# A change to a kernel

A Trainium2 kernel in Tile. Each change is traced through the code before it is run; then its result is given, and at the end why.

## The inputs

From the reference program:

~~~python
D_MODEL = 1024
BATCH = 1
SEQ = 2048
DEPTH = 1
HEAD_DIM = 64
A_HEADS = 6
A_WIDTH = A_HEADS * HEAD_DIM
GMLP_CHUNK = 128
POOL_WINDOWS = (2, 4, 8, 16)
B_GROUPS = len(POOL_WINDOWS)
B_GROUP_DIM = 64
B_WIDTH = B_GROUPS * B_GROUP_DIM
DILATED_CONFIGS = ((128, 1), (512, 4), (2048, 16))
C_HEADS_PER_GROUP = 2
C_GROUPS = len(DILATED_CONFIGS)
C_HEADS = C_GROUPS * C_HEADS_PER_GROUP
C_WIDTH = C_HEADS * HEAD_DIM
C_OUT_WIDTH = C_HEADS_PER_GROUP * HEAD_DIM
MIX_WIDTH = A_WIDTH + B_WIDTH + C_WIDTH
IN_WIDTH = 2 * A_WIDTH + B_WIDTH + 3 * C_WIDTH
OUT_WIDTH = A_WIDTH + B_WIDTH + C_OUT_WIDTH
N_BUCKETS = 32
MAX_DISTANCE = 1024
MEM_LEN = 256
X_HEADS = 4
X_HEAD_DIM = D_MODEL // X_HEADS
D_FF = 128 * ((8 * D_MODEL // 3 + 127) // 128)
CONV_WIDTH = 3
EPS = 1e-6
NEG_INF = -1e30
kernel_name = "hybrid_gmlp_pool_dilated_encoder"
~~~

The reference program's inputs, by name, type and shape:

~~~text
x: float32 [1, 2048, 1024]
mem: float32 [1, 256, 1024]
rel_table: float32 [32, 6]
mem_norm_g: float32 [1024]
norm_mix_g: float32 [1, 1024]
w_in: float32 [1, 1024, 2176]
b_in: float32 [1, 2176]
gmlp_v_g: float32 [1, 6, 64]
gmlp_w_s: float32 [1, 6, 128, 128]
gmlp_b_s: float32 [1, 6, 128]
pool_w: float32 [1, 4, 64, 64]
pool_b: float32 [1, 4, 64]
pool_scale: float32 [1, 256]
w_out: float32 [1, 768, 1024]
b_out: float32 [1, 1024]
norm_mem_g: float32 [1, 1024]
xattn_w_q: float32 [1, 1024, 1024]
xattn_w_kv: float32 [1, 1024, 2048]
xattn_w_o: float32 [1, 1024, 1024]
xattn_b_o: float32 [1, 1024]
norm_ffn_g: float32 [1, 1024]
ffn_w_up: float32 [1, 1024, 5632]
ffn_b_up: float32 [1, 5632]
ffn_conv_w: float32 [1, 3, 5632]
ffn_conv_b: float32 [1, 5632]
ffn_w_down: float32 [1, 2816, 1024]
ffn_b_down: float32 [1, 1024]
final_norm_g: float32 [1024]
~~~

## The kernel

This version passes the check below. Parts that the changes do not touch are left out, as marked.

~~~python
import math
from contextlib import ExitStack
import numpy as np
import concourse.bass as bass
import concourse.tile as tile
from concourse import mybir
from concourse.masks import make_identity
F32 = mybir.dt.float32
F32R = mybir.dt.float32r
I32 = mybir.dt.int32
AF = mybir.ActivationFunctionType
ALU = mybir.AluOpType
AX = mybir.AxisListType
PSUM = bass.MemoryType.PSUM
DRAM = bass.MemoryType.DRAM
P = 128
S = 2048
D = 1024
KD = D // P
NS = S // P
FF = 2816
NF = FF // P
EPS = 1e-6
class Ctx:
# ... lines 25 to 29 left out
    def rsqrt(self, pool, ss, n, width, tag):
        nc = self.nc
        v = pool.tile([P, n], F32, name="rs_v", tag="rs_v" + tag)
        y = pool.tile([P, n], F32, name="rs_y", tag="rs_y" + tag)
        c = pool.tile([P, n], F32, name="rs_c", tag="rs_c" + tag)
        nc.vector.tensor_scalar(v, ss, 1.0 / width, EPS, op0=ALU.mult, op1=ALU.add)
        nc.vector.tensor_scalar(y.bitcast(I32), v.bitcast(I32), 1, None, op0=ALU.arith_shift_right)
        nc.vector.tensor_scalar(y.bitcast(I32), y.bitcast(I32), -1, 0x5F3759DF, op0=ALU.mult, op1=ALU.add)
        for _ in range(3):
            nc.vector.tensor_tensor(c, y, y, op=ALU.mult)
            nc.vector.scalar_tensor_tensor(c, c, -0.5, v, op0=ALU.mult, op1=ALU.mult)
            nc.vector.scalar_tensor_tensor(y, c, 1.5, y, op0=ALU.add, op1=ALU.mult)
        return y
    def split_w(self, pool, src, hi_tag, name, n, hi_eng="pool", lo_eng="dve"):
        nc = self.nc
        hi = pool.tile([P, n], F32R, name=name + "h", tag=hi_tag + "h")
        lo = pool.tile([P, n], F32R, name=name + "l", tag=hi_tag + "l")
        if hi_eng == "pool":
            nc.gpsimd.tensor_scalar(hi, src, 1.0, 1.0, op0=ALU.mult, op1=ALU.mult)
        else:
            nc.scalar.activation(hi, src, AF.Copy)
        eng = nc.vector if lo_eng == "dve" else nc.gpsimd
        eng.tensor_tensor(lo, src, hi.bitcast(F32), op=ALU.subtract)
        return hi, lo
    def mm3(self, out, a, b, start, stop):
        mm = self.nc.tensor.matmul
        mm(out, a[0], b[0], start=start, stop=False)
        mm(out, a[0], b[1], start=False, stop=False)
        mm(out, a[1], b[0], start=False, stop=stop)
    def norm_rows(self, xts, sq, small, width, tag):
        nc = self.nc
        n = len(xts)
        ss = small.tile([P, n], F32, name="ss", tag="ss" + tag)
        for j, xt in enumerate(xts):
            nc.scalar.activation(sq(), xt, AF.Square, accum_out=ss[:, j:j + 1])
        r = self.rsqrt(small, ss, n, width, tag)
        for j, xt in enumerate(xts):
            nc.gpsimd.tensor_scalar(xt, xt, r[:, j:j + 1], 1.0, op0=ALU.mult, op1=ALU.mult)
    def transpose_split(self, xts, widths, g, psum, ptag, hi, lo):
        nc = self.nc
        tot = sum(widths)
        for k in range(KD):
            pt = psum.tile([P, 512], F32, name="pt", tag=ptag)
            for j, xt in enumerate(xts):
                nc.tensor.transpose(pt[:, j * P:(j + 1) * P], xt[:, k * P:(k + 1) * P], self.ident)
            nc.scalar.activation(hi[:, k, :tot], pt[:, :tot], AF.Copy, scale=g[:, k:k + 1])
            nc.vector.scalar_tensor_tensor(lo[:, k, :tot], pt[:, :tot], g[:, k:k + 1],
                                           hi[:, k, :tot].bitcast(F32), op0=ALU.mult, op1=ALU.subtract)
def ffn(cx, x2, w_up, b_up, conv, w_down, b_down, gn, g_fin, out):
    tc, nc = cx.tc, cx.nc
    H = S // 2
# ... lines 81 to 97 stand in the diff
        gk = one.tile([P, KD], F32, name="gk")
# ... lines 99 to 109 stand in the diff
                xt = stp.tile([P, D], F32, name="st", tag="st")
                nc.sync.dma_start(xt, x2[s * P:(s + 1) * P])
                xts.append(xt)
            m = len(xts)
            ss = sm.tile([P, 2, 4], F32, name="ss", tag="ss")
            for j, xt in enumerate(xts):
                for i in range(2):
                    nc.scalar.activation(tp.tile([P, 512], F32, name="sq", tag="t"), xt[:, i * 512:(i + 1) * 512],
                                         AF.Square, accum_out=ss[:, i, j:j + 1])
            st_ = sm.tile([P, 4], F32, name="st_", tag="st_")
            nc.vector.tensor_tensor(st_[:, :m], ss[:, 0, :m], ss[:, 1, :m], op=ALU.add)
# ... lines 121 to 131 stand in the diff
                nc.scalar.activation(hi[:, k, :n], sl, AF.Copy, scale=gk[:, k:k + 1])
                nc.vector.scalar_tensor_tensor(lo[:, k, :n], sl, gk[:, k:k + 1], hi[:, k, :n].bitcast(F32),
                                               op0=ALU.mult, op1=ALU.subtract)
            return hi, lo
        def up_tile(half, f, hts):
            wh, wl = load_w(wup, "wu", w_up[f])
            u = up.tile([P, H + 4], F32, name="u", tag="u")
            if half == 0:
                nc.gpsimd.memset(u[:, 0:1], 0.0)
            else:
                nc.gpsimd.tensor_copy(u[:, 0:3], carry[:, f, 0:3])
                nc.gpsimd.memset(u[:, H + 1:H + 2], 0.0)
            pos = 1 if half == 0 else 3
            for (c0, n), (hh, hl) in zip(cols[half], hts):
                pu = psu.tile([P, 512], F32, name="pu", tag="pu")
                for k in range(KD):
                    a = (wh[:, k * P:(k + 1) * P], wl[:, k * P:(k + 1) * P])
                    cx.mm3(pu[:, :n], a, (hh[:, k, :n], hl[:, k, :n]), k == 0, k == KD - 1)
                nc.scalar.activation(u[:, pos:pos + n], pu[:, :n], AF.Identity, bias=vec[:, 0, f:f + 1])
                pos += n
            if half == 0:
# ... lines 153 to 163 left out
        def act_tile(half, f, hts):
            gt = up_tile(half, f, hts)
            for t in gt:
                nc.scalar.activation(t, t, AF.Silu)
            vt = up_tile(half, f + NF, hts)
            ah = actp.tile([P, H], F32R, name="ah", tag="ah")
            al = actp.tile([P, H], F32R, name="al", tag="al")
            for i in range(2):
                sl = slice(i * 512, (i + 1) * 512)
                nc.vector.tensor_tensor(gt[i], gt[i], vt[i], op=ALU.mult)
                nc.scalar.activation(ah[:, sl], gt[i], AF.Copy)
                nc.vector.tensor_tensor(al[:, sl], gt[i], ah[:, sl].bitcast(F32), op=ALU.subtract)
            return ah, al
        def down(acc, acts, wds):
            for s in range(8):
                for d in range(2):
                    pd = psd.tile([P, 512], F32, name="pd", tag="pd")
                    for i, (a, w) in enumerate(zip(acts, wds)):
                        sl = slice(s * P, (s + 1) * P)
                        dl = slice(d * 512, (d + 1) * 512)
# ... lines 184 to 211 stand in the diff
                                         AF.Square, accum_out=ss[:, i:i + 1])
                nc.vector.tensor_tensor(ss[:, 2:3], ss[:, 0:1], ss[:, 1:2], op=ALU.add)
# ... lines 214 to 220 stand in the diff
    with ExitStack() as es:
        pool = lambda name, bufs, **k: es.enter_context(tc.tile_pool(name=name, bufs=bufs, **k))
        one = pool("a_one", 1)
        hp = pool("a_h", 2)
# ... lines 225 to 268 stand in the diff
            for k in range(KD):
                sl = slice(k * P, (k + 1) * P)
                cx.mm3(pz, (wh[:, sl], wl[:, sl]), (ht[0][:, k], ht[1][:, k]), k == 0, k == KD - 1)
            z = evp.tile([P, 512], F32, name="zt", tag="zt")
            nc.scalar.activation(z, pz, AF.Identity, bias=bt[:, b:b + 1])
            nc.scalar.dma_start(zt[b, :, c * 512:(c + 1) * 512], z)
        def za(c, ht):
            u = vp.tile([P, 4, AH, 64], F32, name="u", tag="u")
            v = vp.tile([P, 4, AH, 64], F32, name="v", tag="v")
            for j in range(4):
                for i, t in ((1, v), (0, u)):
                    pz = ps.tile([P, 512], F32, name="pz", tag="pz")
                    for k in range(KD):
                        sl = slice(j * P, (j + 1) * P)
                        cx.mm3(pz[:, :AW], (ht[0][:, k, sl], ht[1][:, k, sl]),
                               tuple(w[:, k % 2, :] for w in wa[i][k // 2]), k == 0, k == KD - 1)
                    tj = t[:, j].rearrange("p h e -> p (h e)")
                    nc.vector.tensor_tensor(tj, pz[:, :AW], ba[:, i * AW:(i + 1) * AW], op=ALU.add)
                    nc.scalar.activation(tj, tj, AF.Gelu_apprx_tanh)
            sq = vp.tile([P, 4, AH, 64], F32, name="vsq", tag="vl")
            nc.gpsimd.tensor_tensor(sq, v, v, op=ALU.mult)
            ss = sm.tile([P, 4, AH], F32, name="vss", tag="vss")
# ... lines 291 to 293 left out
            nc.vector.tensor_tensor(v, v, r4.unsqueeze(3).to_broadcast([P, 4, AH, 64]), op=ALU.mult)
            nc.gpsimd.tensor_tensor(v, v, vg.rearrange("p (h e) -> p h e", h=AH).unsqueeze(1)
                                    .to_broadcast([P, 4, AH, 64]), op=ALU.mult)
            vh = vp.tile([P, 4, AH, 64], F32R, name="vh", tag="vh")
            vl = vp.tile([P, 4, AH, 64], F32R, name="vl", tag="vl")
            nc.scalar.activation(vh, v, AF.Copy)
            nc.vector.tensor_tensor(vl, v, vh.bitcast(F32), op=ALU.subtract)
            return u, vh, vl
        def gate(c, u, vh, vl):
            for h in range(AH):
                pg = pst.tile([P, 512], F32, name="pt", tag="pt")
                p4 = pg[:, :256].rearrange("p (n e) -> p n e", n=4)
                sl = slice(h * P, (h + 1) * P)
                cx.mm3(p4, (ws[0][:, sl], ws[1][:, sl]), (vh[:, :, h], vl[:, :, h]), True, True)
                nc.vector.scalar_tensor_tensor(u[:, :, h], p4, bs[:, h:h + 1], u[:, :, h], op0=ALU.add, op1=ALU.mult)
            for i in range(3):
                pt = pst.tile([P, 512], F32, name="pt", tag="pt")
                for j in range(4):
                    uj = u[:, j].rearrange("p h e -> p (h e)")
                    nc.tensor.transpose(pt[:, j * P:(j + 1) * P], uj[:, i * P:(i + 1) * P], cx.ident)
# ... lines 314 to 327 stand in the diff
        nc.sync.dma_start(vg, v_g.to_broadcast([P, AW]))
# ... lines 329 to 334 stand in the diff
            for b in range(11):
                t_block(c, b, ht)
                if b == 1 and c < 3:
# ... lines 338 to 369 stand in the diff
        pool = lambda name, bufs, **k: es.enter_context(tc.tile_pool(name=name, bufs=bufs, **k))
        one = pool("m_one", 1)
# ... lines 372 to 382 stand in the diff
        psp = pool("m_psp", 2, space=PSUM)
        pso = pool("m_pso", 2, space=PSUM)
        psk = pool("m_psk", 2, space=PSUM)
        BW = 2560
        og = {g: dr.tile([S, 132], F32, name=f"og{g}") for g in (1, 2)}
        def group(g):
            d = DIL[g]
            L = S // d
            pad = 0 if d == 16 else 64
            LP = L + 2 * pad
            nkt = 1 if d == 16 else 2
            W = nkt * P
            nt = LP // P
            nb = L // P
            def stage(b, pd, dup):
                t = big.tile([P, BW], F32, name="big", tag="big")
                n = (L + 2 * pd) * d
                if pd:
                    nc.gpsimd.memset(t[:, :pd * d], 0.0)
                    nc.gpsimd.memset(t[:, n - pd * d:n], 0.0)
# ... lines 403 to 408 left out
            q, kh, kl = [], [], []
            for a in range(2):
                s = stage(5 + g, pad, a)
                h = qk.tile([P, d, LP], F32R, name=f"kh{a}", tag=f"kh{a}")
                lo = qk.tile([P, d, LP], F32R, name=f"kl{a}", tag=f"kl{a}")
# ... lines 414 to 427 left out
            for i0 in range(0, n, 4):
# ... lines 429 to 433 left out
                nc.scalar.activation(vh[:, i0:i0 + m], pt[:, :m], AF.Copy)
                nc.vector.tensor_tensor(vl[:, i0:i0 + m], pt[:, :m], vh[:, i0:i0 + m].bitcast(F32), op=ALU.subtract)
            mid = qk.tile([P, 2, 256], F32, name="mid", tag="mid")
            for a in range(2):
                off = 192 - pad
                src = tt[g, a, off:off + P * (WB - 1)].rearrange("(q w) -> q w", w=WB - 1)
                nc.sync.dma_start(mid[:, a, :W], src[:, :W])
            masks = [mid, mid, mid]
            if pad:
                for i, sl in ((0, slice(0, 64)), (2, slice(192, 256))):
                    m = qk.tile([P, 2, 256], F32, name=f"mk{i}", tag=f"mk{i}")
                    nc.gpsimd.tensor_copy(m, mid)
                    nc.gpsimd.memset(m[:, :, sl], -1e30)
                    masks[i] = m
            def block(r, b, oe):
                mk = masks[0 if b == 0 else 2 if b == nb - 1 else 1]
                pl = psl.tile([P, 2, 256], F32, name="pl", tag="pl")
                qs = slice(b * P, (b + 1) * P)
                ks = slice(b * P, b * P + W)
# ... lines 453 to 465 stand in the diff
                    for t in range(nkt):
                        nc.tensor.transpose(pt[:, a * nkt + t], lg[:, a, t * P:(t + 1) * P], cx.ident)
                n2 = 2 * nkt
                ph = wk.tile([P, 4, P], F32R, name="ph", tag="ph")
                pl_ = wk.tile([P, 4, P], F32R, name="pl_", tag="pl_")
                nc.scalar.activation(ph[:, :n2], pt[:, :n2], AF.Copy)
                nc.vector.tensor_tensor(pl_[:, :n2], pt[:, :n2], ph[:, :n2].bitcast(F32), op=ALU.subtract)
                po = pso.tile([P, P], F32, name="po", tag="po")
                for a in range(2):
                    es_ = slice(a * 64, (a + 1) * 64)
                    for t in range(nkt):
                        i = a * nkt + t
                        vi = r * nt + b + t
                        cx.mm3(po[:, es_], (ph[:, i], pl_[:, i]), (vh[:, vi, es_], vl[:, vi, es_]),
                               t == 0, t == nkt - 1)
                nc.scalar.activation(oe[:, 0:128], po, AF.Copy)
            return block
        def attention():
            for g in (2, 1):
                blk = group(g)
                d = DIL[g]
                ogv = og[g].rearrange("(l d) c -> d l c", d=d)
                for r in range(d):
                    for b in range(S // d // P):
                        oe = ox.tile([P, 132], F32, name="oe", tag="oe", bufs=4)
                        blk(r, b, oe)
                        nc.scalar.dma_start(ogv[r, b * P:(b + 1) * P, :], oe)
            blk = group(0)
            for c in range(4):
                e = [ox.tile([P, 4, 132], F32, name=f"e{g}", tag=f"e{g}", bufs=2 if g == 0 else 1) for g in range(3)]
                for g in (1, 2):
                    nc.sync.dma_start(e[g], og[g][c * 512:(c + 1) * 512, :].rearrange("(n p) c -> p n c", p=P))
# ... lines 498 to 508 stand in the diff
                    nc.vector.tensor_tensor(wd[:, g], e[g][:, :, 130:132], dm[:, g], op=ALU.mult)
                nc.vector.tensor_tensor(wd[:, 0], wd[:, 0], wd[:, 1], op=ALU.add)
                nc.vector.tensor_tensor(wd[:, 0], wd[:, 0], wd[:, 2], op=ALU.add)
                nc.vector.reciprocal(wd[:, 1], wd[:, 0])
                for g in range(3):
                    nc.vector.tensor_tensor(dm[:, g], dm[:, g], wd[:, 1], op=ALU.mult)
                y = [t[:, :, :128].rearrange("p n (a e) -> p n a e", a=2) for t in e]
                for g in range(3):
                    eng = nc.gpsimd if g == 1 else nc.vector
                    eng.tensor_tensor(y[g], y[g], dm[:, g].unsqueeze(3).to_broadcast([P, 4, 2, 64]), op=ALU.mult)
                nc.vector.tensor_tensor(y[0], y[0], y[2], op=ALU.add)
                nc.vector.tensor_tensor(y[0], y[0], y[1], op=ALU.add)
                pt = psp.tile([P, 4, P], F32, name="pt", tag="pt")
                for j in range(4):
                    nc.tensor.transpose(pt[:, j], e[0][:, j, :128], cx.ident)
                yo = wk.tile([P, 512], F32, name="yo", tag="yo", bufs=1)
                nc.scalar.activation(yo, pt.rearrange("p a e -> p (a e)"), AF.Copy)
                nc.scalar.dma_start(yt[5, :, c * 512:(c + 1) * 512], yo)
        def pooling(i):
            bw = pp.tile([P, P], F32, name="bw", tag="bw")
# ... lines 529 to 531 left out
            wh, wl = cx.split_w(pp, bw, "pw", "pw", P)
# ... lines 533 to 538 left out
            for c in range(4):
# ... lines 540 to 550 left out
                for step in range(2 + 2 * i):
                    lo, hi = ((1, 0), (1, 1), (2, 2), (4, 4))[step]
                    v0, v1 = v0 + lo, v1 - hi
                    last = step == 1 + 2 * i
# ... lines 555 to 562 left out
                if c == 0:
                    nc.vector.tensor_tensor(sv[:, 0:8], sv[:, 0:8], vec[:, 4:12], op=ALU.mult)
                if c == 3:
                    nc.vector.tensor_tensor(sv[:, 504:], sv[:, 504:], vec[:, 12:20], op=ALU.mult)
                nc.vector.scalar_tensor_tensor(sv, sv, vec[:, 2:3], z[:, M:M + 512], op0=ALU.mult, op1=ALU.subtract)
                h, l = cx.split_w(pp, sv, "pzs", "pzs", 512)
                pt = psk.tile([P, 512], F32, name="pp", tag="pk")
                cx.mm3(pt, (wh, wl), (h, l), True, True)
                yo = wk.tile([P, 512], F32, name="yp", tag="ev", bufs=2)
                nc.vector.tensor_scalar(yo, pt, vec[:, 0:1], vec[:, 1:2], op0=ALU.add, op1=ALU.mult)
                nc.scalar.dma_start(yt[3 + i, :, c0:c0 + 512], yo)
        attention()
        pooling(0)
        pooling(1)
        def load_w(src):
            t = st.tile([P, D], F32, name="st", tag="st")
            nc.sync.dma_start(t, src)
            return cx.split_w(kwp, t, "kw", "kw", D)
        gk = one.tile([P, KD], F32, name="gk")
        nc.sync.dma_start(gk, gm)
# ... lines 583 to 595 stand in the diff
        ml = kvp.tile([P, KD, 256], F32R, name="ml")
        for k in range(KD):
            pt = psk.tile([P, 512], F32, name="pt", tag="pk")
            for j, mt in enumerate(mts):
                nc.tensor.transpose(pt[:, j * P:(j + 1) * P], mt[:, k * P:(k + 1) * P], cx.ident)
            nc.scalar.activation(mh[:, k], pt[:, :256], AF.Copy, scale=gk[:, k:k + 1])
# ... lines 602 to 618 stand in the diff
                        pt = psk.tile([P, 512], F32, name="pt", tag="pk")
# ... lines 620 to 628 stand in the diff
                                                 scale=gq[:, 2 * dp + j:2 * dp + j + 1])
                        nc.scalar.dma_start(a_d[2 * dp * P:(2 * dp + 2) * P, h * 256:(h + 1) * 256]
                                            .rearrange("(a p) m -> p a m", p=P), ev)
                else:
                    for mb in range(2):
# ... lines 634 to 643 stand in the diff
                            nc.scalar.activation(evf, pt, AF.Copy)
                            r0 = h * 256 + mb * P
                            nc.scalar.dma_start(vo_d[r0:r0 + P, hs], evf)
def shape_constants():
    dl = np.arange(WB) - 192
    onehot = np.zeros((3, 32, WB), np.float32)
    for g, d in enumerate(DIL):
        rel = dl * d
        ret = (rel > 0).astype(np.int32) * 16
        n = np.abs(rel)
        large = 8 + (np.log(np.maximum(n, 1) / 8) / math.log(1024 / 8) * 8).astype(np.int32)
        b = ret + np.where(n < 8, n, np.minimum(large, 15))
        onehot[g, b, np.arange(WB)] = (np.abs(dl) <= 64)
    mrow = np.where(np.abs(dl) <= 64, 0.0, -1e30).astype(np.float32)[None]
    edge = np.ones((P, 2, 16), np.float32)
    invw = np.ones((P, 2), np.float32)
    for gi, w in enumerate((2, 4, 8, 16)):
        pos = np.arange(S)
        cnt = np.clip(pos + w // 2, 0, S) - np.clip(pos - w // 2, 0, S)
        rows = slice((gi % 2) * 64, (gi % 2) * 64 + 64)
# ... lines 664 to 667 left out
def mix_out_xattn(cx, x, yt, w_out, b_out, a_d, vo_d, b_o, x1_d, x2_d):
    tc, nc = cx.tc, cx.nc
    with ExitStack() as es:
        pool = lambda name, bufs, **k: es.enter_context(tc.tile_pool(name=name, bufs=bufs, **k))
        res = pool("c_res", 1)
        st = pool("c_st", 2)
        sm = pool("c_s", 4)
        def load_w(pl, tag, src, **k):
            t = st.tile([P, D], F32, name="st", tag="st")
            nc.sync.dma_start(t, src)
            return cx.split_w(pl, t, tag, tag, D, **k)
        with ExitStack() as ea:
# ... lines 680 to 687 left out
            for s in range(NS):
                sl = slice(s * P, (s + 1) * P)
# ... lines 690 to 695 left out
                xt = yp.tile([P, D], F32, name="xt", tag="xt")
                nc.sync.dma_start(xt, x[sl])
                nc.gpsimd.tensor_tensor(xt, xt, bo, op=ALU.add)
                for h in range(2):
                    hs = slice(h * 512, (h + 1) * 512)
                    pt = ps.tile([P, 512], F32, name="pt", tag="pt")
# ... lines 702 to 710 left out
        xp = pool("c_x", 3)
        wk = pool("c_w", 2)
        ps = pool("c_ps", 2, space=PSUM)
        pst = pool("c_pst", 2, space=PSUM)
# ... lines 715 to 717 left out
        def evac(src, hi, lo, half):
            hs = slice(4 * half, 4 * half + 4)
# ... lines 720 to 723 left out
                pt = pst.tile([P, 4, P], F32, name="pt", tag="pt")
# ... lines 725 to 728 left out
        def head(s):
            sl = slice(s * P, (s + 1) * P)
            xt = xp.tile([P, D], F32, name="x1", tag="x1")
# ... lines 732 to 735 left out
            ss = sm.tile([P, 1], F32, name="ss", tag="ss")
# ... lines 737 to 740 left out
            pl = ps.tile([P, 4, 256], F32, name="pl", tag="pl")
            plf = pl.rearrange("p h m -> p (h m)")
            for h in range(2):
                hs = slice(h * 512, (h + 1) * 512)
                for k in range(KD):
                    cx.mm3(plf[:, hs], (hh[:, k], hl[:, k]), (am[k][0][:, hs], am[k][1][:, hs]), k == 0, k == KD - 1)
            mx = sm.tile([P, 4], F32, name="mx", tag="mx")
            for h in range(2):
                nc.vector.tensor_reduce(mx[:, 2 * h:2 * h + 2], pl[:, 2 * h:2 * h + 2], axis=AX.X, op=ALU.max)
            nm = sm.tile([P, 4], F32, name="nm", tag="nm")
            nc.vector.tensor_scalar(nm, mx, r, -1.0, op0=ALU.mult, op1=ALU.mult)
            dn = sm.tile([P, 4], F32, name="dn", tag="dn")
            for h in range(4):
                nc.scalar.activation(p[:, h], pl[:, h], AF.Exp, bias=nm[:, h:h + 1], scale=r,
                                     accum_out=dn[:, h:h + 1])
            rd = sm.tile([P, 4], F32, name="rd", tag="rd")
# ... lines 757 to 761 left out
        def tail(s, xt, p):
            sl = slice(s * P, (s + 1) * P)
# ... lines 764 to 766 left out
            for h in range(2):
                hs = slice(h * 512, (h + 1) * 512)
                po = psv.tile([P, 512], F32, name="po", tag="po")
                for k in range(KD):
                    cx.mm3(po, (ph[:, k], pl_[:, k]), (vm[k][0][:, hs], vm[k][1][:, hs]), k == 0, k == KD - 1)
                nc.vector.tensor_tensor(xt[:, hs], xt[:, hs], po, op=ALU.add)
            nc.scalar.dma_start(x2_d[sl], xt)
        prev = None
        for s in range(NS):
            cur = head(s)
            if prev:
                tail(s - 1, *prev)
            prev = cur
        tail(NS - 1, *prev)
def body(tc, x, gmix, w_t, b_t, w_a, b_a, v_g, w_s, b_s, rel, oh, mrow, pw, pb, psc, edge, invw, mem, gm, w_kv, w_qt,
         w_o, gmem, w_out, b_out, b_o, w_up, b_up, conv, w_down, b_down, gffn, gfin, out):
    with tc.tile_pool(name="const", bufs=1) as const, tc.tile_pool(name="scratch", bufs=1, space=DRAM) as dr:
        cx = Ctx(tc, const)
        tt = dr.tile([3, 2, P * WB + P], F32, name="tt")
        zt = dr.tile([11, P, S], F32, name="zt")
        yt = dr.tile([6, P, S], F32, name="yt")
        a_d = dr.tile([D, D], F32, name="a_d")
# ... lines 789 to 796 stand in the diff
def _layout(i):
    col = lambda v: v.reshape(-1, P).T
    blk = lambda w: w.reshape(KD, P, -1, P).transpose(2, 1, 0, 3).reshape(-1, P, D)
    w_in, b_in = i["w_in"][0], i["b_in"][0]
    onehot, mrow, edge, invw = shape_constants()
    f = dict(
        x=i["x"][0], gmix=col(i["norm_mix_g"][0]),
        w_t=blk(w_in[:, 768:]), b_t=col(b_in[768:]),
        w_a=w_in[:, :768].reshape(KD, P, 2, 384).transpose(2, 1, 0, 3).reshape(2, P, KD * 384), b_a=b_in[None, :768],
        v_g=i["gmlp_v_g"].reshape(1, 384), w_s=i["gmlp_w_s"][0].transpose(2, 0, 1).reshape(P, 768),
        b_s=i["gmlp_b_s"][0].T,
        rel=i["rel_table"], oh=onehot, mrow=mrow,
        pw=i["pool_w"][0], pb=i["pool_b"].reshape(2, P).T, psc=i["pool_scale"].reshape(2, P).T,
        edge=edge, invw=invw,
        mem=i["mem"][0], gm=col(i["mem_norm_g"]), w_kv=blk(i["xattn_w_kv"][0]), w_qt=i["xattn_w_q"][0].T,
        w_o=i["xattn_w_o"][0], gmem=col(i["norm_mem_g"][0]),
        w_out=i["w_out"][0], b_out=i["b_out"], b_o=i["xattn_b_o"],
        w_up=blk(i["ffn_w_up"][0]), b_up=i["ffn_b_up"][0].reshape(1, 2 * NF, P).transpose(2, 0, 1),
        conv=np.concatenate([i["ffn_conv_w"][0], i["ffn_conv_b"]]).reshape(4, 2 * NF, P).transpose(2, 0, 1),
        w_down=i["ffn_w_down"][0], b_down=i["ffn_b_down"], gffn=col(i["norm_ffn_g"][0]),
# ... lines 817 to 819 left out
def kernel(**inputs):
# ... lines 821 to 824 left out
    for name, a in _layout({k: np.asarray(v) for k, v in inputs.items()}).items():
        a = np.ascontiguousarray(a)
        arrays[f"in_{name}_dram"] = a
        args.append(nc.dram_tensor(f"in_{name}_dram", a.shape, mybir.dt.from_np(a.dtype), kind="ExternalInput").ap())
    args.append(nc.dram_tensor("out_0_dram", (1, S, D), F32, kind="ExternalOutput").ap()[0])
# ... lines 830 to 833 left out
~~~

## The check

Each version is built for the chip and then run in the instruction-level simulator with its race detector on. The run must end, and the outputs must be finite and agree with the reference within bounds. A version can fail by a data race, a semaphore race, a deadlock, NaN or inf, wrong values, a read of memory that it has not written, or a refusal by the build. The simulator fills memory that was never written with NaN and refuses most reads of bytes that still belong to an earlier tile. Tile gives a tile its slot at its first write; tiles of one tag take their slots in the order in which the code first writes them, while other ready work may be reordered; a deadlock over slots is found when the kernel is built. The race detector takes semaphore waits and drains, with what follows from them, as order. Queue order serves between TensorE's matmuls and transposes, except in the row-tile case below; on another engine it does not order a compute instruction's write after an earlier compute instruction's read, whatever the distance. It also counts as data races, when nothing orders them, two engines on one PSUM bank and 32-partition quadrant, reads included; two matmuls from different row tiles of one tiling mode into one bank and quadrant; and two Pool instructions in which different Q7 cores both read or both write the same 16 partitions, the cores being counted from each operand's start partition. A wait on an engine's compute instruction covers its earlier compute instructions. Most reads of SBUF or PSUM bytes last written under another tensor's name are refused, padding included.

## Change 1, to the kernel above

~~~diff
--- before.py
+++ after.py
@@ -81,17 +81,19 @@
     with ExitStack() as es:
         pool = lambda name, bufs, **k: es.enter_context(tc.tile_pool(name=name, bufs=bufs, **k))
         one = pool("f_one", 1)
-        hp = pool("f_h", 3)
         stp = pool("f_st", 3)
         wup = pool("f_wu", 3)
+        hp = pool("f_h", 1)
         wdp = pool("f_wd", 3)
         actp = pool("f_act", 3)
         accp = pool("f_acc", 8)
         up = pool("f_u", 2)
         tp = pool("f_t", 4)
         sm = pool("f_s", 2)
-        psu = pool("f_psu", 4, space=PSUM)
-        psd = pool("f_psd", 4, space=PSUM)
+        fin = pool("f_fin", 2)
+        psu = pool("f_psu", 3, space=PSUM)
+        psd = pool("f_psd", 3, space=PSUM)
+        pst = pool("f_pst", 2, space=PSUM)
         vec = one.tile([P, 5, 2 * NF], F32, name="vec")
         nc.sync.dma_start(vec[:, 0:1], b_up)
         nc.sync.dma_start(vec[:, 1:5], conv)
@@ -99,11 +101,12 @@
         nc.sync.dma_start(gk, gn)
         carry = one.tile([P, 2 * NF, 4], F32, name="carry")
         cols = {0: [(0, 384), (384, 384), (768, 258)], 1: [(1026, 382), (1408, 384), (1792, 256)]}
+        last = [None]
         def load_w(pl, tag, src):
             st = stp.tile([P, D], F32, name="st", tag="st")
-            nc.sync.dma_start(st, src)
+            last[0] = nc.sync.dma_start(st, src)
             return cx.split_w(pl, st, tag, tag, D)
-        def prep_cols(start, n):
+        def prep_cols(i, start, n):
             s0, s1 = start // P, (start + n + P - 1) // P
             xts = []
             for s in range(s0, s1):
@@ -121,11 +124,12 @@
             r = cx.rsqrt(sm, st_[:, :m], m, D, f"{m}")
             for j, xt in enumerate(xts):
                 nc.gpsimd.tensor_scalar(xt, xt, r[:, j:j + 1], 1.0, op0=ALU.mult, op1=ALU.mult)
-            hi = hp.tile([P, KD, 384], F32R, name="hth", tag="hth")
-            lo = hp.tile([P, KD, 384], F32R, name="htl", tag="htl")
+            w = 258 if i == 2 else 384
+            hi = hp.tile([P, KD, w], F32R, name=f"hth{i}", tag=f"hth{i}")
+            lo = hp.tile([P, KD, w], F32R, name=f"htl{i}", tag=f"htl{i}")
             off = start - s0 * P
             for k in range(KD):
-                pt = psd.tile([P, 512], F32, name="pt", tag="pd")
+                pt = pst.tile([P, 512], F32, name="pt", tag="pt")
                 for j, xt in enumerate(xts):
                     nc.tensor.transpose(pt[:, j * P:(j + 1) * P], xt[:, k * P:(k + 1) * P], cx.ident)
                 sl = pt[:, off:off + n]
@@ -184,28 +188,21 @@
                         cx.mm3(pd, (a[0][:, sl], a[1][:, sl]), (w[0][:, dl], w[1][:, dl]),
                                i == 0, i == len(acts) - 1)
                     nc.vector.tensor_tensor(acc[s][:, dl], acc[s][:, dl], pd, op=ALU.add)
-        for half in range(2):
-            hts = [prep_cols(c, n) for c, n in cols[half]]
+        def load_acc(half):
+            bd = fin.tile([P, D], F32, name="bd", tag="fin")
+            nc.sync.dma_start(bd, b_down.to_broadcast([P, D]))
             acc = []
             for s in range(8):
                 a = accp.tile([P, D], F32, name="acc", tag="acc")
                 nc.sync.dma_start(a, x2[half * H + s * P:half * H + (s + 1) * P])
+                nc.gpsimd.tensor_tensor(a, a, bd, op=ALU.add)
                 acc.append(a)
-            pend = None
-            for g in range(0, NF, 2):
-                acts = [act_tile(half, g, hts)]
-                if pend:
-                    down(acc, *pend)
-                acts.append(act_tile(half, g + 1, hts))
-                pend = (acts, [load_w(wdp, "wd", w_down[f * P:(f + 1) * P]) for f in (g, g + 1)])
-            down(acc, *pend)
-            bd = stp.tile([P, D], F32, name="st", tag="st")
-            nc.sync.dma_start(bd, b_down.to_broadcast([P, D]))
-            gf = stp.tile([P, D], F32, name="st", tag="st")
+            return acc
+        def final(half, acc):
+            gf = fin.tile([P, D], F32, name="gf", tag="fin")
             nc.sync.dma_start(gf, g_fin.to_broadcast([P, D]))
             for s in range(8):
                 a = acc[s]
-                nc.gpsimd.tensor_tensor(a, a, bd, op=ALU.add)
                 ss = sm.tile([P, 4], F32, name="fs", tag="fs")
                 for i in range(2):
                     nc.scalar.activation(tp.tile([P, 512], F32, name="sq", tag="t"), a[:, i * 512:(i + 1) * 512],
@@ -214,7 +211,26 @@
                 r = cx.rsqrt(sm, ss[:, 2:3], 1, D, "f")
                 nc.vector.scalar_tensor_tensor(a, a, r, gf, op0=ALU.mult, op1=ALU.mult)
                 nc.sync.dma_start(out[half * H + s * P:half * H + (s + 1) * P], a)
-def mix_in(cx, x, gn, w_t, b_t, w_a, b_a, v_g, w_s, b_s, zt, yt):
+        hts = [prep_cols(i, c, n) for i, (c, n) in enumerate(cols[0])]
+        for half in range(2):
+            acc = None
+            pend = None
+            for g in range(0, NF, 2):
+                acts = [act_tile(half, g, hts)]
+                if acc is None:
+                    acc = load_acc(half)
+                if pend:
+                    down(acc, *pend)
+                acts.append(act_tile(half, g + 1, hts))
+                pend = (acts, [load_w(wdp, "wd", w_down[f * P:(f + 1) * P]) for f in (g, g + 1)])
+            if half == 0:
+                with tc.issue_after(last[0].ins):
+                    hts = [prep_cols(i, c, n) for i, (c, n) in enumerate(cols[1])]
+            down(acc, *pend)
+            final(half, acc)
+DIL = (1, 4, 16)
+WB = 384
+def mix_in(cx, x, gn, w_t, b_t, w_a, b_a, v_g, w_s, b_s, rel, onehot, mrow, tt, zt, yt):
     tc, nc = cx.tc, cx.nc
     AH = 6
     AW = 384
@@ -225,44 +241,53 @@
         stp = pool("a_st", 3)
         xp = pool("a_x", 4)
         wtp = pool("a_wt", 3)
-        evp = pool("a_ev", 3)
+        evp = pool("a_ev", 2)
+        sqp = pool("a_sq", 1)
         vp = pool("a_v", 1)
         sm = pool("a_s", 2)
         ps = pool("a_ps", 5, space=PSUM)
         pst = pool("a_pst", 3, space=PSUM)
+        dr = pool("a_dr", 1, space=DRAM)
         gk = one.tile([P, KD], F32, name="gk")
         nc.sync.dma_start(gk, gn)
-        def load_w(pl, tag, src, n=D):
+        def load_w(pl, tag, src, n=D, **k):
             st = stp.tile([P, D], F32, name="st", tag="st")
             nc.sync.dma_start(st[:, :n], src)
-            return cx.split_w(pl, st[:, :n], tag, tag, n)
-        def prep(c):
-            xts = []
+            return cx.split_w(pl, st[:, :n], tag, tag, n, **k)
+        def prep_load(c, j, xts):
+            xt = xp.tile([P, D], F32, name="xt", tag="xt")
+            nc.sync.dma_start(xt, x[(4 * c + j) * P:(4 * c + j + 1) * P])
+            xts.append(xt)
+        def prep_tiles():
+            return (hp.tile([P, KD, 512], F32R, name="hth", tag="hth"), hp.tile([P, KD, 512], F32R, name="htl", tag="htl"))
+        def prep_group(xts, j0, ht):
+            hi, lo = ht
+            m = len(xts)
             ss = sm.tile([P, 2, 4], F32, name="ss", tag="ss")
-            for j in range(4):
-                xt = xp.tile([P, D], F32, name="xt", tag="xt")
-                s = 4 * c + j
-                nc.sync.dma_start(xt, x[s * P:(s + 1) * P])
-                xts.append(xt)
             for j, xt in enumerate(xts):
                 for i in range(2):
-                    nc.scalar.activation(evp.tile([P, 512], F32, name="sq", tag="zt"), xt[:, i * 512:(i + 1) * 512],
+                    nc.scalar.activation(sqp.tile([P, 512], F32, name="sq", tag="sq"), xt[:, i * 512:(i + 1) * 512],
                                          AF.Square, accum_out=ss[:, i, j:j + 1])
             s4 = sm.tile([P, 4], F32, name="s4", tag="s4")
-            nc.vector.tensor_tensor(s4, ss[:, 0], ss[:, 1], op=ALU.add)
-            r = cx.rsqrt(sm, s4, 4, D, "p")
+            nc.vector.tensor_tensor(s4[:, :m], ss[:, 0, :m], ss[:, 1, :m], op=ALU.add)
+            r = cx.rsqrt(sm, s4[:, :m], m, D, "p")
             for j, xt in enumerate(xts):
                 nc.gpsimd.tensor_scalar(xt, xt, r[:, j:j + 1], 1.0, op0=ALU.mult, op1=ALU.mult)
-            hi = hp.tile([P, KD, 512], F32R, name="hth", tag="hth")
-            lo = hp.tile([P, KD, 512], F32R, name="htl", tag="htl")
+            cs = slice(j0 * P, (j0 + m) * P)
             for k in range(KD):
                 pt = pst.tile([P, 512], F32, name="pt", tag="pt")
                 for j, xt in enumerate(xts):
                     nc.tensor.transpose(pt[:, j * P:(j + 1) * P], xt[:, k * P:(k + 1) * P], cx.ident)
-                nc.scalar.activation(hi[:, k], pt, AF.Copy, scale=gk[:, k:k + 1])
-                nc.vector.scalar_tensor_tensor(lo[:, k], pt, gk[:, k:k + 1], hi[:, k].bitcast(F32),
+                nc.scalar.activation(hi[:, k, cs], pt[:, :m * P], AF.Copy, scale=gk[:, k:k + 1])
+                nc.vector.scalar_tensor_tensor(lo[:, k, cs], pt[:, :m * P], gk[:, k:k + 1], hi[:, k, cs].bitcast(F32),
                                                op0=ALU.mult, op1=ALU.subtract)
-            return hi, lo
+        def prep(c):
+            xts = []
+            for j in range(4):
+                prep_load(c, j, xts)
+            ht = prep_tiles()
+            prep_group(xts, 0, ht)
+            return ht
         def t_block(c, b, ht):
             wh, wl = load_w(wtp, "wt", w_t[b])
             pz = ps.tile([P, 512], F32, name="pz", tag="pz")
@@ -314,14 +339,27 @@
                 y = evp.tile([P, 512], F32, name="yt", tag="zt")
                 nc.scalar.activation(y, pt, AF.Copy)
                 nc.scalar.dma_start(yt[i, :, c * 512:(c + 1) * 512], y)
-        ht = prep(0)
+        ht = prep_tiles()
+        xts = []
         wa = [[], []]
-        for i in (1, 0):
-            for q in range(4):
-                wa[i].append(tuple(t.rearrange("p (k c) -> p k c", k=2)
-                                   for t in load_w(one, f"wa{i}{q}", w_a[i, :, q * 768:(q + 1) * 768], 768)))
+        def load_wa(i, q, **k):
+            wa[i].append(tuple(t.rearrange("p (k c) -> p k c", k=2)
+                               for t in load_w(one, f"wa{i}{q}", w_a[i, :, q * 768:(q + 1) * 768], 768, **k)))
+        prep_load(0, 0, xts)
+        load_wa(1, 0, hi_eng="act")
+        load_wa(1, 1, hi_eng="act")
+        prep_load(0, 1, xts)
+        prep_group(xts[:1], 0, ht)
+        load_wa(1, 2)
+        load_wa(1, 3)
         ba = one.tile([P, 2 * AW], F32, name="ba")
         nc.sync.dma_start(ba, b_a.to_broadcast([P, 2 * AW]))
+        prep_load(0, 2, xts)
+        prep_load(0, 3, xts)
+        prep_group(xts[1:2], 1, ht)
+        for q in range(4):
+            load_wa(0, q, hi_eng=("act", "pool")[q % 2])
+        prep_group(xts[2:], 2, ht)
         bt = one.tile([P, 11], F32, name="bt")
         nc.sync.dma_start(bt, b_t)
         vg = one.tile([P, AW], F32, name="vg")
@@ -329,6 +367,22 @@
         bs = one.tile([P, AH], F32, name="bs")
         nc.sync.dma_start(bs, b_s)
         ws = load_w(one, "ws", w_s, AH * P)
+        def bias_rows():
+            rt = sm.tile([32, 6], F32, name="rt", bufs=1)
+            nc.sync.dma_start(rt, rel)
+            for g in range(3):
+                oh = evp.tile([32, WB], F32, name="oh", tag="zt")
+                nc.sync.dma_start(oh, onehot[g])
+                pr = pst.tile([2, WB], F32, name="pr", tag="pt")
+                nc.tensor.matmul(pr, rt[:, 2 * g:2 * g + 2], oh, start=True, stop=True)
+                mr = evp.tile([2, WB], F32, name="mr", tag="zt")
+                nc.sync.dma_start(mr, mrow.to_broadcast([2, WB]))
+                nc.vector.tensor_tensor(mr, pr, mr, op=ALU.add)
+                rd = dr.tile([2, WB], F32, name=f"rd{g}")
+                nc.scalar.dma_start(rd, mr)
+                for a in range(2):
+                    nc.scalar.dma_start(tt[g, a, :P * WB].rearrange("(q w) -> q w", w=WB),
+                                        rd[a:a + 1, :].to_broadcast([P, WB]))
         for c in range(4):
             g = za(c, ht)
             nxt = None
@@ -338,32 +392,9 @@
                     nxt = prep(c + 1)
                 if b == 2:
                     gate(c, *g)
+                if b == 6 and c == 1:
+                    bias_rows()
             ht = nxt
-DIL = (1, 4, 16)
-WB = 384
-def bias_tiles(cx, rel, onehot, mrow, tt):
-    tc, nc = cx.tc, cx.nc
-    with ExitStack() as es:
-        p = es.enter_context(tc.tile_pool(name="b_s", bufs=1))
-        pd = es.enter_context(tc.tile_pool(name="b_d", bufs=1, space=DRAM))
-        pp = es.enter_context(tc.tile_pool(name="b_p", bufs=1, space=PSUM))
-        rt = p.tile([32, 6], F32, name="rt")
-        nc.sync.dma_start(rt, rel)
-        mr = p.tile([2, WB], F32, name="mr")
-        nc.sync.dma_start(mr, mrow.to_broadcast([2, WB]))
-        for g in range(3):
-            oh = p.tile([32, WB], F32, name="oh")
-            nc.sync.dma_start(oh, onehot[g])
-            pr = pp.tile([2, WB], F32, name="pr")
-            nc.tensor.matmul(pr, rt[:, 2 * g:2 * g + 2], oh, start=True, stop=True)
-            row = p.tile([2, WB], F32, name="row")
-            nc.vector.tensor_tensor(row, pr, mr, op=ALU.add)
-            rd = pd.tile([2, WB], F32, name=f"rd{g}")
-            nc.sync.dma_start(rd, row)
-            for a in range(2):
-                t = p.tile([P, WB], F32, name="t")
-                nc.sync.dma_start(t, rd[a:a + 1, :].to_broadcast([P, WB]))
-                nc.sync.dma_start(tt[g, a, :P * WB].rearrange("(q w) -> q w", w=WB), t)
 def mixer(cx, zt, yt, tt, pw, pb, psc, edge, invw, mem, gm, w_kv, w_qt, w_o, gx, a_d, vo_d):
     tc, nc = cx.tc, cx.nc
     with ExitStack() as es:
@@ -372,11 +403,12 @@
         big = pool("m_big", 2)
         qk = pool("m_qk", 1)
         wk = pool("m_wk", 2)
+        lgp = pool("m_lg", 3)
         ox = pool("m_ox", 1)
         sm = pool("m_sm", 4)
-        st = pool("m_st", 2)
+        st = pool("m_st", 3)
         kvp = pool("m_kv", 1)
-        kwp = pool("m_kw", 2)
+        kwp = pool("m_kw", 3)
         pp = pool("m_pp", 1)
         dr = pool("m_dr", 1, space=DRAM)
         psl = pool("m_psl", 2, space=PSUM)
@@ -453,13 +485,13 @@
                 for a in range(2):
                     nc.tensor.matmul(pl[:, a, :W], q[a][:, r, qs], kh[a][:, r, ks], start=True, stop=False)
                     nc.tensor.matmul(pl[:, a, :W], q[a][:, r, qs], kl[a][:, r, ks], start=False, stop=True)
-                lg = wk.tile([P, 2, 256], F32, name="lg", tag="lg")
-                nc.vector.tensor_tensor(lg[:, :, :W], pl[:, :, :W], mk[:, :, :W], op=ALU.add)
-                nc.vector.tensor_reduce(oe[:, 128:130], lg[:, :, :W], axis=AX.X, op=ALU.max)
-                nm = sm.tile([P, 2], F32, name="nm", tag="nm")
-                nc.vector.tensor_scalar(nm, oe[:, 128:130], -1.0, None, op0=ALU.mult)
+                lg = lgp.tile([P, 2, 256], F32, name="lg", tag="lg")
                 for a in range(2):
-                    nc.scalar.activation(lg[:, a, :W], lg[:, a, :W], AF.Exp, bias=nm[:, a:a + 1],
+                    nc.vector.tensor_tensor_reduce(out=lg[:, a, :W], in0=pl[:, a, :W], in1=mk[:, a, :W], scale=-1.0,
+                                                   scalar=3e38, op0=ALU.add, op1=ALU.min,
+                                                   accum_out=oe[:, 128 + a:129 + a])
+                for a in range(2):
+                    nc.scalar.activation(lg[:, a, :W], lg[:, a, :W], AF.Exp, scale=-1.0, bias=oe[:, 128 + a:129 + a],
                                          accum_out=oe[:, 130 + a:131 + a])
                 pt = psp.tile([P, 4, P], F32, name="pt", tag="pt")
                 for a in range(2):
@@ -498,11 +530,11 @@
                 for j in range(4):
                     blk(0, 4 * c + j, e[0][:, j])
                 mx = sm.tile([P, 4, 2], F32, name="mx", tag="mx")
-                nc.vector.tensor_tensor(mx, e[0][:, :, 128:130], e[1][:, :, 128:130], op=ALU.max)
-                nc.vector.tensor_tensor(mx, mx, e[2][:, :, 128:130], op=ALU.max)
+                nc.vector.tensor_tensor(mx, e[0][:, :, 128:130], e[1][:, :, 128:130], op=ALU.min)
+                nc.vector.tensor_tensor(mx, mx, e[2][:, :, 128:130], op=ALU.min)
                 dm = sm.tile([P, 3, 4, 2], F32, name="dm", tag="dm")
                 for g in range(3):
-                    nc.vector.tensor_tensor(dm[:, g], e[g][:, :, 128:130], mx, op=ALU.subtract)
+                    nc.vector.tensor_tensor(dm[:, g], mx, e[g][:, :, 128:130], op=ALU.subtract)
                 nc.scalar.activation(dm, dm, AF.Exp)
                 wd = sm.tile([P, 3, 4, 2], F32, name="wd", tag="wd")
                 for g in range(3):
@@ -583,13 +615,17 @@
         gq = one.tile([P, KD], F32, name="gq")
         nc.sync.dma_start(gq, gx)
         mts = []
-        ss = sm.tile([P, 2], F32, name="mss", tag="mss")
+        ss = sm.tile([P, 2, 2], F32, name="mss", tag="mss")
+        s2 = sm.tile([P, 2], F32, name="ms2", tag="ms2")
         for j in range(2):
             mt = st.tile([P, D], F32, name="st", tag="st")
             nc.sync.dma_start(mt, mem[j * P:(j + 1) * P])
-            nc.scalar.activation(kvp.tile([P, D], F32, name="sq", tag="sq"), mt, AF.Square, accum_out=ss[:, j:j + 1])
+            for i in range(2):
+                nc.scalar.activation(wk.tile([P, 512], F32, name="sq", tag="ev"), mt[:, i * 512:(i + 1) * 512], AF.Square,
+                                     accum_out=ss[:, i, j:j + 1])
             mts.append(mt)
-        rr = cx.rsqrt(sm, ss, 2, D, "m")
+        nc.vector.tensor_tensor(s2, ss[:, 0], ss[:, 1], op=ALU.add)
+        rr = cx.rsqrt(sm, s2, 2, D, "m")
         for j, mt in enumerate(mts):
             nc.gpsimd.tensor_scalar(mt, mt, rr[:, j:j + 1], 1.0, op0=ALU.mult, op1=ALU.mult)
         mh = kvp.tile([P, KD, 256], F32R, name="mh")
@@ -602,17 +638,17 @@
             nc.vector.scalar_tensor_tensor(ml[:, k], pt[:, :256], gk[:, k:k + 1], mh[:, k].bitcast(F32),
                                            op0=ALU.mult, op1=ALU.subtract)
         for kind in range(2):
-            kh = kvp.tile([P, KD, 256], F32R, name="kvh", tag="kvh")
-            kl = kvp.tile([P, KD, 256], F32R, name="kvl", tag="kvl")
-            for e in range(8):
-                wh, wl = load_w(w_kv[kind * 8 + e])
-                pt = psk.tile([P, 512], F32, name="pt", tag="pk")
-                for k in range(KD):
-                    sl = slice(k * P, (k + 1) * P)
-                    cx.mm3(pt[:, :256], (wh[:, sl], wl[:, sl]), (mh[:, k], ml[:, k]), k == 0, k == KD - 1)
-                nc.scalar.activation(kh[:, e], pt[:, :256], AF.Copy)
-                nc.vector.tensor_tensor(kl[:, e], pt[:, :256], kh[:, e].bitcast(F32), op=ALU.subtract)
             for h in range(4):
+                kh = kvp.tile([P, 2, 256], F32R, name="kvh", tag="kvh", bufs=2)
+                kl = kvp.tile([P, 2, 256], F32R, name="kvl", tag="kvl", bufs=2)
+                for e in range(2):
+                    wh, wl = load_w(w_kv[kind * 8 + 2 * h + e])
+                    pt = psk.tile([P, 512], F32, name="pt", tag="pk")
+                    for k in range(KD):
+                        sl = slice(k * P, (k + 1) * P)
+                        cx.mm3(pt[:, :256], (wh[:, sl], wl[:, sl]), (mh[:, k], ml[:, k]), k == 0, k == KD - 1)
+                    nc.scalar.activation(kh[:, e], pt[:, :256], AF.Copy)
+                    nc.vector.tensor_tensor(kl[:, e], pt[:, :256], kh[:, e].bitcast(F32), op=ALU.subtract)
                 ws = [load_w((w_qt if kind == 0 else w_o)[(2 * h + i) * P:(2 * h + i + 1) * P, :]) for i in range(2)]
                 if kind == 0:
                     for dp in range(4):
@@ -620,9 +656,8 @@
                         for j in range(2):
                             sl = slice((2 * dp + j) * P, (2 * dp + j + 1) * P)
                             for i in range(2):
-                                e = 2 * h + i
                                 cx.mm3(pt[:, j * 256:(j + 1) * 256], (ws[i][0][:, sl], ws[i][1][:, sl]),
-                                       (kh[:, e], kl[:, e]), i == 0, i == 1)
+                                       (kh[:, i], kl[:, i]), i == 0, i == 1)
                         ev = wk.tile([P, 2, 256], F32, name="ev", tag="ev", bufs=2)
                         for j in range(2):
                             nc.scalar.activation(ev[:, j], pt[:, j * 256:(j + 1) * 256], AF.Copy,
@@ -634,10 +669,9 @@
                         for hf in range(2):
                             pt = psk.tile([P, 512], F32, name="pt", tag="pk")
                             for i in range(2):
-                                e = 2 * h + i
                                 ms = slice(mb * P, (mb + 1) * P)
                                 hs = slice(hf * 512, (hf + 1) * 512)
-                                cx.mm3(pt, (kh[:, e, ms], kl[:, e, ms]), (ws[i][0][:, hs], ws[i][1][:, hs]),
+                                cx.mm3(pt, (kh[:, i, ms], kl[:, i, ms]), (ws[i][0][:, hs], ws[i][1][:, hs]),
                                        i == 0, i == 1)
                             ev = wk.tile([P, 2, 256], F32, name="ev", tag="ev", bufs=2)
                             evf = ev.rearrange("p a b -> p (a b)")
@@ -789,8 +823,7 @@
         vo_d = dr.tile([D, D], F32, name="vo_d")
         x1_d = dr.tile([S, D], F32, name="x1_d")
         x2_d = dr.tile([S, D], F32, name="x2_d")
-        bias_tiles(cx, rel, oh, mrow, tt)
-        mix_in(cx, x, gmix, w_t, b_t, w_a, b_a, v_g, w_s, b_s, zt, yt)
+        mix_in(cx, x, gmix, w_t, b_t, w_a, b_a, v_g, w_s, b_s, rel, oh, mrow, tt, zt, yt)
         mixer(cx, zt, yt, tt, pw, pb, psc, edge, invw, mem, gm, w_kv, w_qt, w_o, gmem, a_d, vo_d)
         mix_out_xattn(cx, x, yt, w_out, b_out, a_d, vo_d, b_o, x1_d, x2_d)
         ffn(cx, x2_d, w_up, b_up, conv, w_down, b_down, gffn, gfin, out)
~~~

### Trace

1. Hunks in order.
- ffn pools: `f_h` goes to 1 buf with tags `hth{i}`/`htl{i}`; new `f_fin` (2); PSUM 3+3+2.
- ffn `load_w` records `last[0]`; `prep_cols` takes `i`, width 258 for i==2, transposes into `pst`.
- `load_acc` and `final` are split out; half-1 prep moves ahead of the last `down`, under `issue_after`.
- mix_in: `a_ev` 2, `a_sq` 1, DRAM pool; prep is split into groups; wa loads interleave; `bias_rows` replaces `bias_tiles`.
- mixer pools: `m_lg` 3, `m_st` 3, `m_kw` 3.
- `block`: `tensor_tensor_reduce` with negated logits and min; the merge uses min.
- mem norm in two halves on tag `ev`; kh/kl per head, bufs 2.
- `body` drops the `bias_tiles` call.

2. Does ffn fit in SBUF? Bytes per partition, new version:
- one: vec 880→896, gk 32, carry 704: 1632
- st 3×4096 = 12288; wu 2×3×4096 = 24576; wd 24576
- h: 2×(12288+12288+8256) = 65664, earlier 73728
- act 24576; acc 32768; u 2×4128 = 8256; t 8192; fin 8192; sm under 1 KiB
The sum is 210720, with sm about 700 and const about 512: near 211.9 KB. The Trainium skill, "SBUF — State Buffer", gives about 208 KiB (212992) usable. Net growth over the old version is 8192−8064 = 128 bytes. Lines 153 to 163 are left out. By the printed tiles it fits with about 1 KiB spare. PSUM: 3+3+2 = 8 banks of [P,512] fp32.

3. Are the ffn widths right? Group 2 has n=258 in half 0 and n=256 in half 1, both ≤258. For (768,258): s0=6, s1=9, three tiles, off 0. For (1026,382): s0=8, s1=11, off=2, slice 2:384. `up_tile` reads `hh[:, k, :n]`, the range that was written.

4. Can the ffn slots deadlock? Each half-1 `hth{i}` needs the half-0 tile released. Its readers are the up matmuls through f=21, all traced earlier. The three xt tiles take three `st` slots; the previous holders are wd stagings, freed by `split_w`.
At g=20, `down(pend18)` runs before the loads of wd20 and wd21, so for their `wd` slots those loads wait only on a `down` traced earlier. `issue_after` places the xt DMAs behind the wd21 load, which has no dependence on them.
Act slots at g=20: 18, 19 and 20 are live, and act21 takes the slot of 18 after `down(pend18)`. The three slots suffice.

5. `fin` and `acc` across halves. The tag order is bd0, gf0, bd1, gf1 over 2 slots. bd0 is freed after eight gpsimd adds, gf0 after `final(0)`. `load_acc(1)` needs acc slots freed by the out-DMAs of `final(0)`, which needs `down(0)`, gf0 and `t` slots for `sq`. `final(0)` is traced before `act_tile(1,0)`, so its `t` tiles are written first. No cycle forms. The bias is added once, before the `down` adds, which gives the same sum.

6. mix_in start, slots by hand. `xt` has four slots for four tiles. `st` stagings are freed by `split_w`; with `hi_eng="act"` the line is `activation(hi, src, AF.Copy)`, SBUF fp32 into an F32R tile, the same dtype pair as `activation(vh, v, AF.Copy)`. The groups write cs = 0:128, 128:256 and 256:512, so all 512 columns of `hi`/`lo` are written before `za(0)`. `ss[:, :, :m]` and `pt[:, :m*P]` are read only where written. The rsqrt tag "p" holds n = 1, 1, 2, 4 and is sized to the maximum. wa[1] is appended q=0..3 and wa[0] q=0..3, matching `wa[i][k // 2]`. SBUF: ev 6144 becomes 4096 plus sq 2048, and rt adds 32 bytes.

7. `bias_rows` on tag `zt` with 2 slots. At c=1, b=6 the order is z, oh0, mr0, oh1, mr1, oh2, mr2, z. oh is freed by the matmul; mr is freed by the `rd` DMA. mr0 needs the slot of z, freed by z's store, or of oh0. For its slot each tile waits only on earlier tiles of the tag, whose readers are traced earlier.
The matmul has K=32, output 2 partitions × 384 fp32 = 1536 B, in its own `pt` tile, so no other live tile shares that bank. `tensor_tensor(mr, pr, mr)` has one PSUM input. The DMA rd→tt is DRAM to DRAM with a broadcast source; the Trainium skill, "DMA: Bandwidth & Descriptors", lets a source repeat and wants each destination element named once. The `(q w)` view does so. `rd` is written and then read as one tile, so Tile puts the wait in. The mixer reads `tt[off : off+128·383]`, ending at most at 192+49024 = 49216; the accessed last element is 192+127·383+W−1. For pad=0, W=128: 48960. For pad=64: 128+48641+255 = 49024. Both are below P·WB = 49152, inside the written range.

8. Attention algebra. If out = (in0+in1)·scale, then lg = −(pl+mk) and `oe[128+a]` = min(3e38, min lg) = −max. Exp computes exp(−lg + bias) = exp(logit − max), as before. Masked entries hold +1e30 and give exp(−1e30) = 0. Merge: mx = min of −max_g = −M, and dm = mx − e_g = max_g − M ≤ 0. This matches the old values. The instruction has one PSUM input, and the ScalarE reads of `oe` and `lg` are tile dependencies. Columns 128:132 of `oe` are all written before the store. The Trainium skill does not say what `scale` and `scalar` mean in `tensor_tensor_reduce`; the algebra holds for the natural reading. The trace cannot confirm the call's signature.

9. mixer space and `ev`. Changes: lg +2048, st +4096, kw +8192, sq −4096, kvh/kvl 16384→8192. Net +2048 bytes. The total cannot be formed, since some of the qk tiles lie in omitted lines. The `sq` tile on tag `ev` passes no `bufs`; pool `wk` has 2, equal to the explicit `bufs=2`. Size is 2048 B for all. `ss[:, i, j]` is written for all four pairs before `s2` reads it.

10. Per-head kv. h=0, kind 0 loads w_kv[0], [1]; h=3, kind 1 loads [14], [15]. Local index i equals the old e−2h. The kw sequence per head is wA, wB, ws0, ws1 over 3 slots: ws1 takes wA's slot, freed by its matmuls, which need nothing later. The next head's wA waits at most for the slot of wB or ws0, whose readers come first in trace order. `mts` hold two of three `st` slots until the transposes end. kh holds 2 bufs with one head live per use.

11. Weighing. No fault is certain on the printed lines. The open risks are all at build: the `tensor_tensor_reduce` call, ffn space with about 1 KiB spare, and the mixer's +2 KiB. The riskiest new access is the ScalarE bias read of `oe[:, 128 + a:129 + a]`, closed by `accum_out=oe[:, 128 + a:129 + a]` writing the same tile slice, which Tile orders. The forecast is a pass, with a build refusal as the likeliest alternative.

Verdict before the run: it passes the check (chance of passing: 66 in 100).

### Result

The version deadlocked.

~~~text
DeadlockException: Deadlock detected!
Tile u_10984 (needed by I-10985, InstMemset from kernel.py::144) is waiting for a slot of tag 'u' (without tag= or offset=, a tile's tag is its name) of pool 'f_u' (bufs=2); all of that tag's slots are held by u_10758, u_10855.
Tile st_10663 (needed by I-10664, InstDMACopy from kernel.py::114) is waiting for a slot of tag 'st' (without tag= or offset=, a tile's tag is its name) of pool 'f_st' (bufs=3); all of that tag's slots are held by st_10574, st_10576, st_10578.
Tile acc_17358 (needed by I-17359, InstDMACopy from kernel.py::197) is waiting for a slot of tag 'acc' (without tag= or offset=, a tile's tag is its name) of pool 'f_acc' (bufs=8); all of that tag's slots are held by acc_10954, acc_10957, acc_10960, acc_10963, acc_10966, acc_10969, acc_10972, acc_10975.
Tile gf_23122 (needed by I-23123, InstDMACopy from kernel.py::203) is waiting for a slot of tag 'fin' of pool 'f_fin' (bufs=2); all of that tag's slots are held by bd_17356, gf_16970.
Tile pt_10627 (needed by I-10628, InstMatmult from kernel.py::134) is waiting for a slot of tag 'pt' (without tag= or offset=, a tile's tag is its name) of pool 'f_pst' (bufs=2); all of that tag's slots are held by pt_10615, pt_10621.
Tile hth1_10613 (needed by I-10619, InstActivation from kernel.py::136) is waiting for a slot of tag 'hth1' (without tag= or offset=, a tile's tag is its name) of pool 'f_h' (bufs=1); all of that tag's slots are held by hth1_10524.
If the tiles on a line above must be live at the same time, raise bufs= for their tag or give some of them another tag.
  line 863, in kernel: with tile.TileContext(nc) as tc:
~~~

## Trying a fix

The last line of the message shows hth1_10613, needed by I-10619, waiting on the single slot of tag 'hth1', held by hth1_10524. Both belong to the first half's preparation. In `prep_cols(i, start, n)` the squaring loop `for i in range(2)` rebinds the argument, so every call ends with i == 1: all three groups take `hth1`/`htl1` with w = 384. The first group's tiles stay live for every `up_tile` of the half, and each `up_tile` also needs the later groups. The second group cannot evacuate pt_10615 and pt_10621, so pt_10627, st_10663 and u_10984 wait too; the acc and gf lines follow. The argument added by the change set this off. It needs a name that the loop leaves alone; renaming it touches only changed lines. No other printed function has this slip.

~~~diff
--- before.py
+++ after.py
@@ -107,5 +107,5 @@
             last[0] = nc.sync.dma_start(st, src)
             return cx.split_w(pl, st, tag, tag, D)
-        def prep_cols(i, start, n):
+        def prep_cols(ci, start, n):
             s0, s1 = start // P, (start + n + P - 1) // P
             xts = []
@@ -125,7 +125,7 @@
             for j, xt in enumerate(xts):
                 nc.gpsimd.tensor_scalar(xt, xt, r[:, j:j + 1], 1.0, op0=ALU.mult, op1=ALU.mult)
-            w = 258 if i == 2 else 384
-            hi = hp.tile([P, KD, w], F32R, name=f"hth{i}", tag=f"hth{i}")
-            lo = hp.tile([P, KD, w], F32R, name=f"htl{i}", tag=f"htl{i}")
+            w = 258 if ci == 2 else 384
+            hi = hp.tile([P, KD, w], F32R, name=f"hth{ci}", tag=f"hth{ci}")
+            lo = hp.tile([P, KD, w], F32R, name=f"htl{ci}", tag=f"htl{ci}")
             off = start - s0 * P
             for k in range(KD):
~~~

Each group now has its own tags, and a second-half group waits only for up matmuls traced earlier, so the cycle opens. `f_h` grows from 24576 bytes per partition in the failing build to 65664. With the other printed ffn tiles and const this comes to about 212000 of about 212800 bytes, only 128 above the passing version. The values from `tensor_tensor_reduce` are still untested. A pass is likelier than not. Chance of passing: 73 in 100.

The patched version passed the check.

The run confirms that separate tags per group open the cycle, that the larger `f_h` builds and that the values agree; the patched version was not run on a chip. The patch cures the fault and gives up no part of the change and no overlap. It does not prove each hunk alone, nor the space total, which lacks left-out lines. "The last line of the message" is the last of its `Tile` lines; two more follow.

## Why change 1 failed

The rule comes from the message: tiles that must be live at the same time need more `bufs` or separate tags. All three column groups must be live together, because every `up_tile` runs `zip(cols[half], hts)`, and a group is free only after all 44 `up_tile` calls of the half.

In the earlier kernel the same loop `for i in range(2):` was harmless: no parameter was named `i`, and tag `hth` had 3 slots. The cycle lies in the code's own dependencies.

On a chip. The build stops while the instructions are being ordered, so no program exists and nothing reaches a chip.

The trace in hindsight. Step 4 went wrong: "Each half-1 `hth{i}` needs the half-0 tile released." It assumed three distinct tags and tested only the hand-over between halves. No step followed the value of `i` from the new signature to its use.

Steps 1 and 2 share the assumption; the column counts of step 3 also fit the 384-wide tiles of the failing version. "Width 258 for i==2" never applies in the failing version. Step 2's "2×(12288+12288+8256) = 65664" describes the patched version, so the sum of 210720 and the spare of about 1 KiB do not describe the failing one. Step 4's "through f=21" is short: `up_tile(half, f + NF, hts)` reads the tiles through f=43. Its "the previous holders are wd stagings" holds for two of the three `st` slots: the last three stagings before the half-1 preparation are those of `w_up[43]`, wd20 and wd21. All three are freed by `split_w`, so this slip hides no fault.

The build risks of step 11, space and `tensor_tensor_reduce`, were not faults: the patched version keeps the call and the mixer's tiles, and it builds with the larger ffn tiles. Step 11's "No fault is certain on the printed lines" is false, since the parameter, the loop that rebinds it, the tags and the one-slot pool are all printed.

To carry over. When a change adds a parameter to an existing function and builds tile tags or shapes from it, check the unchanged body for a loop that rebinds that name, and write out the actual tag string for each call. Then count the tiles live at once on each tag against its `bufs`.
